# A change to a kernel

A Trainium2 kernel in raw Bass for eight cores. Each change is traced through the code before it is run; then its result is given, and at the end why.

## The inputs

From the reference program:

~~~python
D_MODEL = 1024
BATCH = 8
SEQ = 2048
DEPTH = 2
DEC_BATCH = 128
DEC_SEQ = 1
PAST_LEN = 16384
PAGE_SIZE = 128
D_A = D_MODEL
N_GROUPS_A = 4
CHUNK = 128
D_B = D_MODEL
CONV_W = 3
D_C = D_MODEL
POOL_WINDOWS = (2, 4, 8, 16)
N_GROUPS_C = len(POOL_WINDOWS)
G_C = D_C // N_GROUPS_C
POOL_BUF = max(POOL_WINDOWS) - 1
D_FF = 4 * D_MODEL
N_BRANCH = 3
ALPHA = float((2 * DEPTH) ** 0.25)
BETA = float((8 * DEPTH) ** -0.25)
LN_EPS = 1e-5
IN_SPLITS = (D_A, 2 * D_A, 2 * D_A + D_B, 2 * D_A + 2 * D_B, 2 * D_A + 3 * D_B, 2 * D_A + 3 * D_B + D_C)
D_IN = 2 * D_A + 3 * D_B + D_C + N_BRANCH * D_MODEL
kernel_name = "hybrid_gmlp_conv_pool_decoder_step"
def setup_inputs(seed: int = 0) -> dict:
    key = jax.random.key(seed)
    ks = jax.random.split(key, 24)
    f32 = jnp.float32
    nrm = lambda k, shape, s: (jax.random.normal(k, shape, f32) * s).astype(f32)
    return {
        'x_prompt': nrm(ks[0], (BATCH, SEQ, D_MODEL), 1.0),
        'x_sample': nrm(ks[1], (DEC_BATCH, DEC_SEQ, D_MODEL), 1.0),
        'state_conv': nrm(ks[2], (DEPTH, DEC_BATCH, CONV_W - 1, D_B), 1.0),
        'state_pool': nrm(ks[3], (DEPTH, DEC_BATCH, POOL_BUF, D_C), 1.0),
        'w_in': nrm(ks[4], (DEPTH, D_MODEL, D_IN), D_MODEL ** -0.5),
        'lnv_g': 1.0 + nrm(ks[5], (DEPTH, D_A), 0.02),
        'lnv_b': nrm(ks[6], (DEPTH, D_A), 0.02),
        'w_spatial': nrm(ks[7], (DEPTH, N_GROUPS_A, CHUNK, CHUNK), CHUNK ** -0.5),
        'b_spatial': 1.0 + nrm(ks[8], (DEPTH, N_GROUPS_A, CHUNK), 0.02),
        'w_proj_a': nrm(ks[9], (DEPTH, D_A, D_MODEL), BETA * D_A ** -0.5),
        'conv_w': nrm(ks[10], (DEPTH, CONV_W, D_B), CONV_W ** -0.5),
        'conv_b': nrm(ks[11], (DEPTH, D_B), 0.02),
        'w_proj_b': nrm(ks[12], (DEPTH, D_B, D_MODEL), BETA * D_B ** -0.5),
        'w_pool': nrm(ks[13], (DEPTH, N_GROUPS_C, G_C, G_C), G_C ** -0.5),
        'pool_scale': 0.5 + nrm(ks[14], (DEPTH, D_C), 0.1),
        'w_proj_c': nrm(ks[15], (DEPTH, D_C, D_MODEL), BETA * D_C ** -0.5),
        'w_o': nrm(ks[16], (DEPTH, D_MODEL, D_MODEL), BETA * D_MODEL ** -0.5),
        'ln1_g': 1.0 + nrm(ks[17], (DEPTH, D_MODEL), 0.02),
        'ln1_b': nrm(ks[18], (DEPTH, D_MODEL), 0.02),
        'w_ff1': nrm(ks[19], (DEPTH, D_MODEL, D_FF), D_MODEL ** -0.5),
        'w_ff2': nrm(ks[20], (DEPTH, D_FF, D_MODEL), BETA * D_FF ** -0.5),
        'ln2_g': 1.0 + nrm(ks[21], (DEPTH, D_MODEL), 0.02),
        'ln2_b': nrm(ks[22], (DEPTH, D_MODEL), 0.02),
    }
~~~

## The kernel

This version passes the check below. Parts that the changes do not touch are left out, as marked.

~~~python
import numpy as np
from contextlib import ExitStack
import concourse.bass as bass
import concourse.mybir as mybir
from concourse.bass_utils import run_bass_kernel_spmd
F32 = mybir.dt.float32
BF16 = mybir.dt.bfloat16
AF = mybir.ActivationFunctionType
ALU = mybir.AluOpType
D = 1024
DEPTH = 2
NCORE = 8
SEQ = 2048
NSAMP = 16
NPASS = 2
PT = SEQ // NPASS
SP_ = NSAMP
NTOK = PT + 128
NT128 = PT // 128
WT_S = [(0, 384), (384, 384), (768, 256 + SP_)]
WT_P = [(0, 512), (512, 512)]
ALPHA = float((2 * DEPTH) ** 0.25)
LN_EPS = 1e-5
POOL_W = (2, 4, 8, 16)
HALO = 16
NSLOT = 10
NFA = 4
NFB = 2
C_U, C_V, C_BG, C_CG, C_XB, C_XC, C_GATE = 0, 1024, 2048, 3072, 4096, 5120, 6144
PV_LNVG, PV_LNVB, PV_CW0, PV_CW1, PV_CW2, PV_CB, PV_PS = range(7)
NPV = 7
STEPS = [(l, p) for l in range(DEPTH) for p in range(NPASS)]
NSTEP = len(STEPS)
def has_samples(k):
    return STEPS[k][1] == 0
def n_tiles(k):
    return 9 if has_samples(k) else 8
def blocks(k):
    return WT_S if has_samples(k) else WT_P
def block_tiles(k, w):
    return list(range(3 * w, 3 * w + 3)) if has_samples(k) else list(range(4 * w, 4 * w + 4))
def block_of(k, i):
    return i // 3 if has_samples(k) else i // 4
def next_layer(k):
    l, p = STEPS[k]
    return l + 1 if p == NPASS - 1 and l + 1 < DEPTH else None
def tile_width(i):
    return 128 if i < NT128 else SP_
def merge_items(k):
    return [(jp, jj, w) for jp in range(4) for jj in range(2) for w in range(len(blocks(k)))]
class Counts:
    def __init__(self, nc, es, known):
        self.nc = nc
        self.es = es
        self.known = known
        self.table = {}
        self.sems = {}
        self.n = {}
    def sem(self, name):
        if name not in self.sems:
            self.sems[name] = self.es.enter_context(self.nc.semaphore(name))
        return self.sems[name]
    def up(self, name, *events):
        self.n[name] = self.n.get(name, 0) + 1
        for ev in events:
            self.table[ev] = (name, self.n[name])
        return self.sem(name), 1
    def landed(self, name, *events):
        self.n[name] = self.n.get(name, 0) + 16
        for ev in events:
            self.table[ev] = (name, self.n[name])
        return self.sem(name), 16
    def at(self, *ev):
        return self.known.get(ev, ("unknown", 1))
    def final(self, name):
        return self.known.get(("final", name), ("unknown", 1))
    def put(self, key, place):
        self.table[("place", key)] = place
    def place(self, key):
        return self.known.get(("place", key), 0)
    def close(self):
        for name in self.n:
            self.table[("final", name)] = (name, self.n[name])
        return self.table
class Seq:
    def __init__(self, e, counts):
        self.e = e
        self.counts = counts
        self.seen = {}
    def wait_ge(self, name, value):
        if self.seen.get(name, 0) < value:
            self.seen[name] = value
            self.e.wait_ge(self.counts.sem(name), value)
class Rotor:
    def __init__(self, n):
        self.n = n
        self.held = []
    def take(self, key):
        self.held.append(key)
        i = len(self.held) - 1
        return i % self.n, (self.held[i - self.n] if i >= self.n else None)
class Banks:
    def __init__(self):
        self.age = [0] * 8
        self.held = [None] * 8
        self.n = 0
    def take(self, banks, key):
        self.n += 1
        before = []
        for b in banks:
            self.age[b] = self.n
            if self.held[b] is not None and self.held[b] not in before:
                before.append(self.held[b])
            self.held[b] = key
        return banks[0], before
    def one(self, key):
        return self.take([min(range(8), key=lambda b: (self.age[b], b))], key)
    def two(self, key):
        q = min(range(4), key=lambda q: (max(self.age[2 * q], self.age[2 * q + 1]), q))
        return self.take([2 * q, 2 * q + 1], key)
    def keep(self, b):
        self.age[b] = self.age[b + 1] = 1 << 30
    def release(self, b):
        self.n += 1
        self.age[b] = self.age[b + 1] = self.n
# ... lines 126 to 146 left out
STAGE = stage_order()
STAGE_N = {key: n for n, key in enumerate(STAGE)}
def stage_row(key):
    return STAGE_N[key] % 2
def stage_before(key):
    n = STAGE_N[key]
    return STAGE[n - 2] if n >= 2 else None
def small_order():
    out = {}
    for k in range(NSTEP):
        for kind in ("v", 0, 2):
            for i in range(n_tiles(k)):
                out[(k, kind, i)] = len(out) % 8
    return out
SMALL = small_order()
# ... lines 162 to 184 left out
def write_program(known):
    nc = bass.Bass("TRN2", target_bir_lowering=False)
    es = ExitStack()
    C = Counts(nc, es, known)
    at, up, landed = C.at, C.up, C.landed
    def din(name, shape):
        return nc.dram_tensor(name, list(shape), F32, kind="ExternalInput").ap()
    def dout(name, shape):
        return nc.dram_tensor(name, list(shape), F32, kind="ExternalOutput").ap()
# ... lines 194 to 223 left out
    hx = nc.dram_tensor("hx", [NPASS, 9 * 128, D], F32, kind="Internal").ap()
    w_pp = nc.dram_tensor("w_pp", [DEPTH, D, D], BF16, kind="Internal").ap()
    def sb(name, shape, dt=F32):
        return es.enter_context(nc.sbuf_tensor(name, list(shape), dt))
    R = sb("R", [128, 9, D])
    T = sb("T", [128, 8, NTOK], BF16)
# ... lines 230 to 242 left out
    ident = sb("ident", [128, 128])
    identb = sb("identb", [128, 128], BF16)
    ones = sb("ones", [128, 128])
    maskt = sb("maskt", [128, 128])
# ... lines 247 to 262 left out
    ps = es.enter_context(nc.psum_tensor("ps", [128, 8 * 512], F32))
    hv = B2[:, :].rearrange("p (c t) -> p c t", c=8)
    xb = B2[:, :].rearrange("p (i d) -> p i d", i=9)
    mg = B1[:, 0:8 * NTOK].rearrange("p (c t) -> p c t", c=8)
    av = mg
    xh = B1[:, :].rearrange("p (i d) -> p i d", i=9)
    fold_view = xctm[:, :, :].rearrange("p a d -> p (a d)").rearrange("p (m n) -> p m n", m=8)
    def bank(key, a, n):
        b = C.place(key)
        return ps[:, b * 512 + a:b * 512 + a + n]
    def pv(l, v, c):
        i = (l * NPV + v) * 8 + c
        return pvec[:, i:i + 1]
    def unit(key):
        return ring[:, C.place(key), :, :]
    def dunit(key):
        s = min(C.place(key), NSLOT - 2)
        return ring[:, s:s + 2, :, :].rearrange("p a k n -> p (a k n)").rearrange("p (k n) -> p k n", k=8)
    def pool_state(key):
        return ring[:, C.place(key), :, :].rearrange("p k n -> p (k n)").rearrange("p (h d) -> p h d", h=2)
    def x_source(k, i):
        l, p = STEPS[k]
        if l == 0:
            return x_p[p * PT + i * 128:p * PT + (i + 1) * 128, :]
        return hx[p, i * 128:(i + 1) * 128, :]
    block = es.enter_context(nc.Block())
    @block.gpsimd
    def _(engine):
        q = Seq(engine, C)
        place = [0]
        held = [None] * NSLOT
        def slot(key):
            s = place[0] % NSLOT
            place[0] += 1
            if held[s] is not None:
                q.wait_ge(*at("used", held[s]))
            held[s] = key
            C.put(key, s)
            return s
        def load_unit(key, src):
            s = slot(key)
            engine.dma_start(out=ring[:, s, :, :], in_=src.rearrange("(kc p) n -> p kc n", p=128)).then_inc(
                *landed(f"weights_in_{s}", ("in", key)))
        def load_dunit(key, src):
            place[0] += place[0] % 2
            s = place[0] % NSLOT
            slot(key)
            slot(key)
            C.put(key, s)
            view = ring[:, s:s + 2, :, :].rearrange("p a k n -> p (a k n)").rearrange("p (k n) -> p k n", k=8)
            engine.dma_start(out=view, in_=src.rearrange("(kc p) n -> p kc n", p=128)).then_inc(
                *landed(f"weights_in_{s}", ("in", key)))
        def first_x(i):
            if i < NT128:
                engine.dma_start(out=xb[:, i, :], in_=x_p[i * 128:(i + 1) * 128, :]).then_inc(
                    *landed(f"x_in_{i}", ("xb", 0, i)))
            else:
                q.wait_ge(*at("rows zeroed"))
                engine.dma_start(out=xb[0:SP_, 8, :], in_=x_s[0:SP_, :]).then_inc(*landed(f"x_in_{i}", ("xb", 0, i)))
        def merge_loads(k, br, proj):
            l = STEPS[k][0]
            for jp in range(4):
                if br == 2:
                    q.wait_ge(*at("wpp", l, jp // 2))
                load_unit(("wproj", k, br, jp), proj[l, :, jp * 256:(jp + 1) * 256])
                c0 = C_GATE + br * D + jp * 256
                load_unit(("wgate", k, br, jp), w_in[l, :, c0:c0 + 256])
        def load_dunit_in_two(key, src):
            s = place[0] % NSLOT
            slot(key)
            slot(key)
            C.put(key, s)
            view = ring[:, s:s + 2, :, :].rearrange("p a k n -> p (a k n)").rearrange("p (k n) -> p k n", k=8)
            for n in range(2):
                engine.dma_start(out=view[:, :, n * 256:(n + 1) * 256],
                                 in_=src[:, n * 256:(n + 1) * 256].rearrange("(kc p) n -> p kc n", p=128)).then_inc(
                    *landed(f"weights_in_{s + n}", ("in", key, n)))
        first_x(0)
        for k in range(NSTEP):
# ... lines 342 to 380 left out
            for g in range(4):
# ... lines 382 to 389 left out
                if g == 1 and k + 1 < NSTEP:
                    q.wait_ge(*at("branch done", k, 2))
                    for i in range(n_tiles(k + 1)):
                        if STEPS[k + 1][0] > 0:
                            q.wait_ge(*at("stored", k - 1, i))
                        engine.dma_start(out=xb[:, i, :], in_=x_source(k + 1, i)).then_inc(
                            *landed(f"x_in_{i}", ("xb", k + 1, i)))
    @block.tensor
    def _(engine):
        q = Seq(engine, C)
        banks = Banks()
        def one(key):
            b, before = banks.one(key)
            for old in before:
                q.wait_ge(*at("taken", old))
            C.put(key, b)
            return b
        def two(key):
            b, before = banks.two(key)
            for old in before:
                q.wait_ge(*at("taken", old))
            C.put(key, b)
            return b
        def accumulate(out, pairs):
            n = len(pairs)
            for m, (a, b) in enumerate(pairs):
                ins = engine.matmul(out, a, b, start=m == 0, stop=m == n - 1)
            return ins
        def columns(b, a, n):
            return ps[:, b * 512 + a:b * 512 + a + n]
        def transpose_x(i):
            b = one(("xt", i))
            pt = ps[:, b * 512:(b + 1) * 512].bitcast(BF16)
            q.wait_ge(*at("setup"))
            q.wait_ge(*at("xb", 0, i))
            for c in range(8):
                ins = engine.transpose(pt[:, c * 128:(c + 1) * 128], xb[:, i, c * 128:(c + 1) * 128], identb[:, :])
            ins.then_inc(*up("pe_transposed", ("xt", i)))
        def transpose_rows(key, src):
            b = two(key)
            for c in range(8):
                ins = engine.transpose(columns(b, c * 128, 128), src[:, c * 128:(c + 1) * 128], ident[:, :])
            ins.then_inc(*up("pe_transposed", ("transposed", key)))
        def v_half(k, i, h, b):
            key = ("v", k, i)
            q.wait_ge(*at("x in T", k, i))
            if k == 0 and i < 4:
                q.wait_ge(*at("x in T low", k, i))
            wv = dunit(("wv", k, h))
            if k == 0 and h == 0:
                for n in range(2):
                    q.wait_ge(*at("in", ("wv", k, h), n))
                    ins = accumulate(columns(b, n * 256, 256),
                                     [(T[:, kc, i * 128:(i + 1) * 128], wv[:, kc, n * 256:(n + 1) * 256])
                                      for kc in range(8)])
                ins.then_inc(*up("pe_v", (key, h), *([("used", ("wv", k, h))] if i == n_tiles(k) - 1 else [])))
                return
            q.wait_ge(*at("in", ("wv", k, h)))
            ev = [(key, h)] + ([("used", ("wv", k, h))] if i == n_tiles(k) - 1 else [])
            accumulate(columns(b + h, 0, 512),
                       [(T[:, kc, i * 128:(i + 1) * 128], wv[:, kc, :]) for kc in range(8)]).then_inc(
                *up("pe_v", *ev))
        def v_tile(k, i, b=None):
            if b is None:
                b = two(("v", k, i))
                v_half(k, i, 0, b)
            else:
                banks.release(b)
            v_half(k, i, 1, b)
        def layer_sums(l):
            b = one(("sums", l))
            q.wait_ge(*at("masked", l))
            engine.matmul(columns(b, 0, 512), ones[:, :], stage[:, stage_row(("lcw", l)), 0:512], start=True,
                          stop=True).then_inc(*up("pe_sums", ("sums", l)))
        def conv_state(l):
            q.wait_ge(*at("conv state", l))
            transpose_rows(("cst", l), stage[:, stage_row(("cst", l)), :])
        def w_stationary(key, wkey, cc, src, k, w, sem, *ev):
            t0, n = blocks(k)[w]
            b = one(key)
            q.wait_ge(*at("in", wkey))
            wu = unit(wkey)
            accumulate(columns(b, 0, n),
                       [(wu[:, kc, cc * 128:(cc + 1) * 128], src[:, kc, t0:t0 + n]) for kc in range(8)]).then_inc(
                *up(sem, key, *ev))
        def merge(k, br):
            items = merge_items(k)
            nw = len(blocks(k))
            for t in range(len(items) + 2):
                if t < len(items):
# ... lines 480 to 491 left out
        def fold(k, h, m):
            wc = dunit(("wc", k, h))
            g, kk = m // 2, m % 2
            b = one(("fold", k, h, m))
            q.wait_ge(*at("wpT", k))
            q.wait_ge(*at("in", ("wc", k, h)))
            ev = [("used", ("wc", k, h))] if m == 7 else []
            accumulate(columns(b, 0, 512),
                       [(wpT[:, g * 2 + dd, kk * 128:(kk + 1) * 128], wc[:, g * 2 + dd, :]) for dd in range(2)]
                       ).then_inc(*up("pe_fold", ("fold", k, h, m), *ev))
        def x_stationary(key, wkeys, src, i, sem, *ev):
            b = two(key)
            for h in range(2):
                q.wait_ge(*at("in", wkeys[h]))
                wh = dunit(wkeys[h])
                ins = accumulate(columns(b + h, 0, 512),
                                 [(src[:, kc, i * 128:(i + 1) * 128], wh[:, kc, :]) for kc in range(8)])
            ins.then_inc(*up(sem, key, *ev))
        def pool_tile(k, i):
            l, p = STEPS[k]
# ... lines 512 to 515 left out
            q.wait_ge(*at("pool consts"))
            cur = xccar[:, :] if i == NT128 - 1 else xctm[:, C.place(("xc", k, i)), :]
            first = i == 0 and p == 0
            if i == 0:
                prev = xccar[:, :]
            else:
                prev = xccar[:, :] if i == NT128 else xctm[:, C.place(("xc", k, i - 1)), :]
            if i == NT128:
                q.wait_ge(*at("in", ("spool", k)))
                st = pool_state(("spool", k))
            for cc in range(8):
                g = cc // 2
                o = columns(b, cc * 128, n)
                cs = slice(cc * 128, (cc + 1) * 128)
                if i < NT128:
                    ins = engine.matmul(o, cur[:, cs], bands[:, g * 3 + (1 if first else 0), :], start=True, stop=first)
                    if not first:
                        ins = engine.matmul(columns(b, cc * 128, HALO), prev[:, cs], bands[:, g * 3 + 2, 0:HALO],
                                            start=False, stop=True)
                else:
                    engine.matmul(o, st[:, 0, cs], selb[:, 0, g, :], start=True, stop=False)
                    engine.matmul(o, st[:, 1, cs], selb[:, 1, g, :], start=False, stop=False)
                    ins = engine.matmul(o, cur[:, cs], i8wb[:, g, :], start=False, stop=True)
            ins.then_inc(*up("pe_pool", key, *([("used", ("spool", k))] if i == NT128 else [])))
        def ff1(k, g, j, w):
            for i in block_tiles(k, w):
                q.wait_ge(*at("h in T", k, i))
            ev = [("used", ("wf1", k, g, j // 2))] if j % 2 == 1 and w == len(blocks(k)) - 1 else []
            w_stationary(("f1", k, g, j, w), ("wf1", k, g, j // 2), j % 2, T, k, w, "pe_f1", *ev)
        def ff2(k, g, i):
            key = ("f2", k, g, i)
            pair = k == NSTEP - 1 and g == 3
            b = two(key)
            qs = (2, 3) if pair else (g,)
            for qq in qs:
                q.wait_ge(*at("squared", k, qq, block_of(k, i)))
            for h in range(2):
                pairs = []
                for qq, src in zip(qs, (av, hv)):
                    q.wait_ge(*at("in", ("wf2", k, qq, h)))
                    wf = dunit(("wf2", k, qq, h))
                    pairs += [(src[:, kc, i * 128:(i + 1) * 128], wf[:, kc, :]) for kc in range(8)]
                ev = [("used", ("wf2", k, qq, h)) for qq in qs] if i == n_tiles(k) - 1 else []
                accumulate(columns(b + h, 0, 512), pairs).then_inc(*up("pe_f2", (key, h), *ev))
        for k in range(NSTEP):
            l, p = STEPS[k]
            nt, nw = n_tiles(k), len(blocks(k))
            if k == 0:
                early = {}
                for i in range(3):
                    transpose_x(i)
                    early[i] = two(("v", 0, i))
                    banks.keep(early[i])
                    v_half(0, i, 0, early[i])
                transpose_x(3)
                for i in range(9):
                    if 5 <= i + 2 < 9:
                        transpose_x(i + 2)
                    v_tile(0, i, early.get(i))
                    if i == 2:
                        transpose_x(4)
                    if i == 7:
                        layer_sums(0)
            else:
                for i in range(nt):
                    v_tile(k, i)
            for cp in range(4):
                if k == 0 and cp == 1:
                    conv_state(0)
                if has_samples(k) and cp == 1:
                    q.wait_ge(*at("xhs", k))
                    transpose_rows(("xhs", k), stage[:, stage_row(("xhs", k)), :])
                if has_samples(k) and cp == 2:
                    q.wait_ge(*at("vn", k))
                    transpose_rows(("cvs", k), zsf[:, :, :].rearrange("p c t -> p (c t)"))
                for cc in range(2):
                    c = cp * 2 + cc
                    g = c // 2
                    for w in range(nw):
                        ev = [("used", ("wu", k, cp))] if cc == 1 and w == nw - 1 else []
                        w_stationary(("u", k, c, w), ("wu", k, cp), cc, T, k, w, "pe_u", *ev)
                        b = one(("sp", k, c, w))
                        tl = block_tiles(k, w)
                        q.wait_ge(*at("xh", k, tl[-1]))
                        q.wait_ge(*at("layer consts", l))
                        for i in tl:
                            if i < NT128:
                                ins = engine.matmul(columns(b, (i - tl[0]) * 128, 128), xh[:, i, c * 128:(c + 1) * 128],
                                                    WsT[:, g, :], start=True, stop=True)
                            else:
                                ins = engine.matmul(columns(b, (i - tl[0]) * 128, SP_), xh[:, 8, c * 128:(c + 1) * 128],
                                                    WsS[:, g, :], start=True, stop=True)
                        ins.then_inc(*up("pe_spatial", ("sp", k, c, w)))
            merge(k, 0)
            if p == 0:
# ... lines 611 to 613 left out
            for cp in range(4):
                if next_layer(k) and cp == 2:
                    layer_sums(next_layer(k))
                for cc in range(2):
                    c = cp * 2 + cc
                    for w in range(nw):
                        for kind in ("cg", "xb", "bg"):
                            ev = [("used", ("w" + kind, k, cp))] if cc == 1 and w == nw - 1 else []
                            w_stationary((kind, k, c, w), ("w" + kind, k, cp), cc, T, k, w, "pe_conv", *ev)
# ... lines 623 to 638 left out
            for t in range(nt):
                q.wait_ge(*at("merged", k, block_of(k, t)))
                ev = [("used", ("wo", k, h)) for h in range(2)] if t == nt - 1 else []
                x_stationary(("wos", k, t), [("wo", k, h) for h in range(2)], mg, t, "pe_wo", *ev)
            for w in range(nw):
                for j in range(8):
                    ff1(k, 0, j, w)
            for g in range(4):
                if g > 0:
                    for j in range(8):
                        for w in range(nw):
                            ff1(k, g, j, w)
                if k == NSTEP - 1 and g == 2:
                    continue
                for i in range(nt):
                    ff2(k, g, i)
    @block.scalar
    def _(engine):
        q = Seq(engine, C)
        rows = Rotor(NFA)
        xrows = Rotor(4)
        def f_row(key):
            s, old = rows.take(key)
            if old is not None:
                q.wait_ge(*at("fa free", old))
            C.put(("fa", key), s)
            return s
        def x_row(key):
            s, old = xrows.take(key)
            if old is not None and old[0] == "hrow" and old[2] == 0:
                q.wait_ge(*at("x row free", old))
            C.put(key, s)
            return s
        def to_stage(key, src, n=128):
            old = stage_before(key)
            if old is not None:
                q.wait_ge(*at("stage free", old))
            return engine.activation(out=stage[0:n, stage_row(key), :], in_=src, func=AF.Copy)
        def transposed_x(i):
            b = C.place(("xt", i))
            q.wait_ge(*at("xt", i))
            pt = ps[:, b * 512:(b + 1) * 512].bitcast(BF16)
            if i < 4:
                engine.activation(out=T[:, 4:8, i * 128:(i + 1) * 128],
                                  in_=pt.rearrange("p (c t) -> p c t", c=8)[:, 4:8, :],
                                  func=AF.Copy).then_inc(*up("act_x_in_T", ("x in T", 0, i)))
                return
            engine.activation(out=T[:, :, i * 128:(i + 1) * 128], in_=pt.rearrange("p (c t) -> p c t", c=8),
                              func=AF.Copy).then_inc(*up("act_x_in_T", ("x in T", 0, i), ("taken", ("xt", i))))
        def v_root(k, i):
            s = SMALL[(k, "v", i)]
            q.wait_ge(*at("v stats", k, i))
            q.wait_ge(*at("setup"))
            engine.activation(out=sm[:, s, 0:1], in_=mv[:, s, 1:2], func=AF.Sqrt, bias=epsb[:, :],
                              scale=1.0).then_inc(*up("act_root", ("v root", k, i)))
        def v_norm(k, i):
            key = ("v", k, i)
            s = SMALL[(k, "v", i)]
            q.wait_ge(*at("v scale", k, i))
            ev = [("taken", key)] if i < 8 else []
            engine.activation(out=xh[:, i, :], in_=bank(key, 0, 1024), func=AF.Identity, bias=sm[:, s, 2:3],
                              scale=sm[:, s, 1:2]).then_inc(*up("act_xh", ("xh", k, i), *ev))
            if i == 8:
                skey = ("xhs", k)
                if stage_before(skey):
                    q.wait_ge(*at("stage free", stage_before(skey)))
                engine.activation(out=stage[:, stage_row(skey), :], in_=bank(key, 0, 1024), func=AF.Identity,
                                  bias=sm[:, s, 2:3], scale=sm[:, s, 1:2]).then_inc(
                    *up("act_xh", ("xhs", k), ("taken", key)))
        def merge(k, br):
            for t, (jp, jj, w) in enumerate(merge_items(k)):
                n = blocks(k)[w][1]
                key = ("gate", k, br, t)
                s = f_row(key)
                q.wait_ge(*at(*key))
                engine.activation(out=fa[:, s, 0:n], in_=bank(key, 0, n), func=AF.Sigmoid).then_inc(
                    *up("act_gate", ("sigmoid", k, br, t), ("taken", key)))
        def fold(k, h, m):
            key = ("fold", k, h, m)
            if h == 1:
                q.wait_ge(*at("wpp", STEPS[k][0], 0))
            q.wait_ge(*at(*key))
            engine.activation(out=fold_view[:, m, :], in_=bank(key, 0, 512), func=AF.Copy).then_inc(
                *up("act_fold", ("folded", k, h, m), ("taken", key)))
        def norm_sums(k, gi, i):
            s = SMALL[(k, gi, i)]
            q.wait_ge(*at("summed", k, gi, i))
            engine.activation(out=sm[:, s, 2:3], in_=stat[:, s, 0:1], func=AF.Identity, scale=-1.0 / D).then_inc(
                *up("act_norm", ("mean", k, gi, i)))
            q.wait_ge(*at("mean", k, gi, i))
            engine.activation(out=mv[:, s, 1:2], in_=stat[:, s, 0:1], func=AF.Identity, bias=epsd[:, :],
                              scale=sm[:, s, 2:3]).then_inc(*up("act_norm", ("centre", k, gi, i)))
            x = x_row(("hrow", k, gi, i))
            engine.activation(out=xctm[:, x, :], in_=R[:, i, :], func=AF.Square, accum_out=stat[:, s, 1:2]).then_inc(
                *up("act_norm", ("squares", k, gi, i)))
        def norm_root(k, gi, i):
            s = SMALL[(k, gi, i)]
            q.wait_ge(*at("squares", k, gi, i))
            engine.activation(out=sm[:, s, 0:1], in_=stat[:, s, 1:2], func=AF.Sqrt, bias=mv[:, s, 1:2],
                              scale=1.0).then_inc(*up("act_norm", ("root", k, gi, i)))
        def half(k, i):
            q.wait_ge(*at("normed", k, 0, i))
            engine.activation(out=xctm[:, C.place(("hrow", k, 0, i)), :], in_=R[:, i, :], func=AF.Copy).then_inc(
                *up("act_half", ("half", k, i)))
        def relu(k, g, j, w):
            n = blocks(k)[w][1]
            key = ("f1", k, g, j, w)
            s = f_row(key)
            q.wait_ge(*at(*key))
            engine.activation(out=fa[:, s, 0:n], in_=bank(key, 0, n), func=AF.Relu).then_inc(
                *up("act_relu", ("relu", k, g, j, w)))
        for k in range(NSTEP):
# ... lines 751 to 768 left out
            if has_samples(k):
# ... lines 770 to 773 left out
                for c in range(8):
                    ev = [("vn", k), ("taken", key), ("stage free", key)] if c == 7 else []
                    engine.activation(out=zsf[:, c, 0:SP_], in_=bank(key, c * 128, SP_), func=AF.Identity,
                                      bias=pv(l, PV_LNVB, c), scale=pv(l, PV_LNVG, c)).then_inc(*up("act_vn", *ev))
                key = ("cvs", k)
                q.wait_ge(*at("transposed", key))
                to_stage(key, ps[0:SP_, C.place(key) * 512:C.place(key) * 512 + 1024], SP_).then_inc(
                    *up("act_rows", ("rows", key), ("taken", key)))
            merge(k, 0)
            if p == 0:
# ... lines 784 to 786 left out
            for c in range(8):
                for w in range(nw):
# ... lines 789 to 792 left out
                    q.wait_ge(*at(*key))
                    engine.activation(out=fa[:, s, 0:n], in_=bank(key, 0, n), func=AF.Copy).then_inc(
                        *up("act_cg", ("c gate", k, c, w), ("taken", key)))
                    q.wait_ge(*at("z", k, c, w))
                    zi = C.place(("z", k, c, w))
                    engine.activation(out=fa[:, s, 0:mm], in_=zbuf[:, zi, 0:mm], func=AF.Identity,
                                      bias=pv(l, PV_CB, c), scale=pv(l, PV_CW0, c)).then_inc(
                        *up("act_tap", ("tap", k, c, w)))
                    if mm < n:
                        q.wait_ge(*at("z sample", k, c))
                        engine.activation(out=fa[:, s, mm:n], in_=zsb[:, c, :, 0], func=AF.Identity,
                                          bias=pv(l, PV_CB, c), scale=pv(l, PV_CW0, c)).then_inc(
                            *up("act_tap", ("tap sample", k, c)))
# ... lines 806 to 810 left out
            for t in range(nt + 1):
                if t == 1:
                    key = ("cro", k)
                    q.wait_ge(*at("transposed", key))
                    to_stage(key, ps[0:SP_ + 2, C.place(key) * 512:C.place(key) * 512 + 1024], SP_ + 2).then_inc(
                        *up("act_rows", ("rows", key), ("taken", key)))
                if t < nt:
                    key = ("xcp", k, t)
# ... lines 819 to 825 left out
                    q.wait_ge(*at(*key))
                    engine.activation(out=cur, in_=bank(key, 0, 1024), func=AF.Copy).then_inc(
                        *up("act_xc", ("xc", k, t), *([] if extra else [("taken", key)])))
                    if extra:
                        to_stage(("xco", k), bank(key, 0, 1024)).then_inc(
                            *up("act_rows", ("rows", ("xco", k)), ("taken", key)))
                if t >= 1:
                    i = t - 1
# ... lines 834 to 837 left out
                    engine.activation(out=hv[:, :, i * 128:i * 128 + n],
                                      in_=bank(key, 0, 1024).rearrange("p (c t) -> p c t", c=8)[:, :, 0:n],
                                      func=AF.Copy).then_inc(*up("act_pooled", ("taken", key), *ev))
            merge(k, 2)
            end = nt - 1
# ... lines 843 to 869 left out
    def _(engine):
# ... lines 871 to 878 left out
        engine.memset(R[:, 8, :], 0.0)
        engine.memset(xb[:, 8, :], 0.0).then_inc(*up("dve_setup", ("rows zeroed",)))
        engine.tensor_copy(out=identb[:, :], in_=ident[:, :]).then_inc(*up("dve_setup", ("setup",)))
        def v_stats(k, i):
            key = ("v", k, i)
            s = SMALL[(k, "v", i)]
            b = C.place(key)
            for h in range(2):
                q.wait_ge(*at(key, h))
                engine.bn_stats(out=stat[:, s, h * 6:(h + 1) * 6], in_=ps[:, (b + h) * 512:(b + h + 1) * 512]).then_inc(
                    *up("dve_v", ("v halves", k, i)))
            q.wait_ge(*at("v halves", k, i))
            engine.bn_aggr(out=mv[:, s, :], in_=stat[:, s, :]).then_inc(*up("dve_v", ("v stats", k, i)))
        def v_scale(k, i):
            s = SMALL[(k, "v", i)]
            q.wait_ge(*at("v root", k, i))
            engine.reciprocal(out=sm[:, s, 1:2], in_=sm[:, s, 0:1]).then_inc(*up("dve_v", ("v recip", k, i)))
            q.wait_ge(*at("v recip", k, i))
            engine.scalar_tensor_tensor(out=sm[:, s, 2:3], in0=mv[:, s, 0:1], scalar=-1.0, in1=sm[:, s, 1:2],
                                        op0=ALU.mult, op1=ALU.mult).then_inc(*up("dve_v", ("v scale", k, i)))
        def masks(l):
            st = stage[:, stage_row(("lcw", l)), 0:512].rearrange("p (g t) -> p g t", g=4)
            q.wait_ge(*at("layer loads", l))
            q.wait_ge(*at("mask"))
            for g in range(4):
                ins = engine.tensor_tensor(out=st[:, g, :], in0=st[:, g, :], in1=maskt[:, :], op=ALU.mult)
            ins.then_inc(*up("dve_layer", ("masked", l)))
            q.wait_ge(*at("masked", l))
            engine.tensor_copy(out=WsT[:, :, :], in_=st)
            for g in range(4):
                engine.tensor_scalar(out=WsS[:, g, :], in0=ident[:, 0:SP_], scalar1=ws00[:, g:g + 1], scalar2=None,
                                     op0=ALU.mult)
        def layer_sums(l):
# ... lines 912 to 915 left out
            for c in range(8):
                g = c // 2
                engine.scalar_tensor_tensor(out=Bias2[:, c, :], in0=bank(key, g * 128, 128), scalar=pv(l, PV_LNVB, c),
                                            in1=bs3[:, g, :], op0=ALU.mult, op1=ALU.add)
                ins = engine.scalar_tensor_tensor(out=Bias2s[:, c:c + 1], in0=ws00[:, g:g + 1],
                                                  scalar=pv(l, PV_LNVB, c), in1=bs0[:, g:g + 1],
                                                  op0=ALU.mult, op1=ALU.add)
            ins.then_inc(*up("dve_layer", ("layer consts", l), ("taken", key), ("stage free", ("lcw", l)),
                             ("stage free", ("lcb", l))))
        def conv_state(l):
            key = ("cst", l)
            q.wait_ge(*at("transposed", key))
            for c in range(8):
                ins = engine.tensor_copy(out=zsb[:, c, :, 0:2],
                                         in_=bank(key, c * 128, 2 * SP_).rearrange("p (b k) -> p b k", k=2))
            ins.then_inc(*up("dve_layer", ("taken", key), ("stage free", key)))
        def f_row(key):
            s, _old = frows.take(key)
            return s
        def merge(k, br):
            for t, (jp, jj, w) in enumerate(merge_items(k)):
                t0, n = blocks(k)[w]
                j = jp * 2 + jj
                key = ("proj", k, br, t)
                s = C.place(("fa", ("gate", k, br, t)))
                q.wait_ge(*at("sigmoid", k, br, t))
                q.wait_ge(*at(*key))
                ev = [("taken", key), ("fa free", ("gate", k, br, t))]
                if br == 0:
                    engine.tensor_tensor(out=mg[:, j, t0:t0 + n], in0=fa[:, s, 0:n], in1=bank(key, 0, n),
# ... lines 946 to 967 left out
        def fold(k, h, m):
            key = ("fold", k, h, m)
            if h == 1:
                q.wait_ge(*at("wpp", STEPS[k][0], 0))
            q.wait_ge(*at(*key))
            engine.tensor_copy(out=fold_view[:, m, :], in_=bank(key, 0, 512)).then_inc(
                *up("dve_fold", ("folded", k, h, m), ("taken", key)))
        def conv_block(k, c, w):
            l, p = STEPS[k]
            t0, n = blocks(k)[w]
            m = min(n, PT - t0)
            s = C.place(("fa", ("cg", k, c, w)))
            zi, _old = zrows.take((k, c, w))
            C.put(("z", k, c, w), zi)
            xkey = ("xb", k, c, w)
            q.wait_ge(*at("c gate", k, c, w))
            q.wait_ge(*at(*xkey))
            engine.tensor_tensor(out=zbuf[:, zi, 2:2 + m], in0=fa[:, s, 0:m], in1=bank(xkey, 0, m), op=ALU.mult).then_inc(
                *up("dve_z", ("z body", k, c, w), *([("taken", xkey)] if m == n else [])))
            if w > 0:
                zp, mp = (zi - 1) % 3, blocks(k)[w - 1][1]
# ... lines 989 to 1001 left out
            if m < n:
                engine.tensor_tensor(out=zsb[:, c, :, 2], in0=fa[:, s, m:n], in1=bank(xkey, m, n - m),
                                     op=ALU.mult).then_inc(*up("dve_z", ("z sample", k, c), ("taken", xkey)))
                q.wait_ge(*at("z sample", k, c))
                engine.tensor_copy(out=zsf[:, c, 0:SP_], in_=zsb[:, c, :, 2]).then_inc(
# ... lines 1007 to 1029 left out
            engine.tensor_tensor(out=hv[:, c, t0:t0 + n], in0=fa[:, s, 0:n], in1=bank(bkey, 0, n), op=ALU.mult).then_inc(
                *up("dve_conv", ("taken", bkey), ("fa free", ("cg", k, c, w)), *ev))
        def norm_sum(k, gi, i):
            key = ("wos", k, i) if gi == 0 else ("f2", k, 3, i)
            s = SMALL[(k, gi, i)]
            acc = stat[:, s, 0:1]
            if gi == 0:
                q.wait_ge(*at("R", k, i))
                q.wait_ge(*at(*key))
                engine.scalar_tensor_tensor(out=R[:, i, :], in0=R[:, i, :], scalar=ALPHA, in1=bank(key, 0, 1024),
                                            op0=ALU.mult, op1=ALU.add, accum_out=acc).then_inc(
                    *up("dve_norm", ("summed", k, gi, i), ("taken", key)))
            else:
                q.wait_ge(*at("added", k, 1 if k == NSTEP - 1 else 2, i))
                q.wait_ge(*at(key, 1))
                engine.scalar_tensor_tensor(out=R[:, i, :], in0=bank(key, 0, 1024), scalar=1.0, in1=R[:, i, :],
                                            op0=ALU.mult, op1=ALU.add, accum_out=acc).then_inc(
                    *up("dve_norm", ("summed", k, gi, i), ("taken", key)))
        def norm_center(k, gi, i):
            s = SMALL[(k, gi, i)]
            key = ("ln", k, gi, i)
            if i < 2 and gi == 0:
                q.wait_ge(*at("stage free", stage_before(key)))
            q.wait_ge(*at("ln in", STEPS[k][0]))
            q.wait_ge(*at("mean", k, gi, i))
            engine.scalar_tensor_tensor(out=stage[:, stage_row(key), :], in0=R[:, i, :], scalar=sm[:, s, 2:3],
                                        in1=lnbc[:, gi, :], op0=ALU.add, op1=ALU.mult).then_inc(
                *up("dve_norm", ("centered", k, gi, i)))
        def norm_scale(k, gi, i):
            s = SMALL[(k, gi, i)]
            key = ("ln", k, gi, i)
            q.wait_ge(*at("root", k, gi, i))
            engine.reciprocal(out=sm[:, s, 1:2], in_=sm[:, s, 0:1]).then_inc(*up("dve_norm", ("recip", k, gi, i)))
            q.wait_ge(*at("recip", k, gi, i))
            engine.scalar_tensor_tensor(out=R[:, i, :], in0=stage[:, stage_row(key), :], scalar=sm[:, s, 1:2],
                                        in1=lnbc[:, gi + 1, :], op0=ALU.mult, op1=ALU.add).then_inc(
                *up("dve_norm", ("normed", k, gi, i), ("stage free", key)))
        def product(k, g, j, w):
            t0, n = blocks(k)[w]
            key = ("f1", k, g, j, w)
            s = C.place(("fa", key))
            out = hv if k == NSTEP - 1 and g == 3 else av
            q.wait_ge(*at("relu", k, g, j, w))
            ev = [("squared", k, g, w)] if j == 7 else []
            engine.tensor_tensor(out=out[:, j, t0:t0 + n], in0=fa[:, s, 0:n], in1=bank(key, 0, n), op=ALU.mult).then_inc(
                *up("dve_square", ("taken", key), ("fa free", key), *ev))
        for k in range(NSTEP):
            l, p = STEPS[k]
            nt, nw = n_tiles(k), len(blocks(k))
            if k == 0:
                for i in range(4):
                    key = ("xt", i)
                    q.wait_ge(*at(*key))
                    q.wait_ge(*at("x in T", 0, i))
                    pt = ps[:, C.place(key) * 512:(C.place(key) + 1) * 512].bitcast(BF16)
                    engine.tensor_copy(out=T[:, 0:4, i * 128:(i + 1) * 128],
                                       in_=pt.rearrange("p (c t) -> p c t", c=8)[:, 0:4, :]).then_inc(
                        *up("dve_x_in_T", ("x in T low", 0, i), ("taken", key)))
                for i in range(9):
                    v_stats(0, i)
                    v_scale(0, i)
                    if i == 6:
                        masks(0)
                    if i == 7:
                        layer_sums(0)
            else:
                for t in range(nt + 1):
                    if t < nt:
                        v_stats(k, t)
                    if t >= 1:
                        v_scale(k, t - 1)
            for c in range(8):
                if k == 0 and c == 2:
                    conv_state(0)
                for w in range(nw):
                    t0, n = blocks(k)[w]
                    m = min(n, PT - t0)
                    skey, ukey = ("sp", k, c, w), ("u", k, c, w)
                    f = f_row(skey)
                    q.wait_ge(*at(*skey))
                    nb = m // 128
                    engine.scalar_tensor_tensor(out=fb[:, f, 0:m].rearrange("p (j t) -> p j t", j=nb),
                                                in0=bank(skey, 0, m).rearrange("p (j t) -> p j t", j=nb),
                                                scalar=pv(l, PV_LNVG, c),
                                                in1=Bias2[:, c:c + 1, :].to_broadcast([128, nb, 128]),
                                                op0=ALU.mult, op1=ALU.add).then_inc(
                        *up("dve_spatial", *([("taken", skey), ("spatial", k, c, w)] if m == n else [])))
                    if m < n:
                        engine.scalar_tensor_tensor(out=fb[:, f, m:n], in0=bank(skey, m, n - m),
                                                    scalar=pv(l, PV_LNVG, c),
                                                    in1=Bias2s[:, c:c + 1].to_broadcast([128, SP_]),
                                                    op0=ALU.mult, op1=ALU.add).then_inc(
                            *up("dve_spatial", ("taken", skey), ("spatial", k, c, w)))
                    q.wait_ge(*at("spatial", k, c, w))
                    q.wait_ge(*at(*ukey))
                    engine.tensor_tensor(out=hv[:, c, t0:t0 + n], in0=fb[:, f, 0:n], in1=bank(ukey, 0, n),
                                         op=ALU.mult).then_inc(
                        *up("dve_spatial", ("taken", ukey), *([("branch", k, 0, w)] if c == 7 else [])))
            if p == 0:
                pool_weights(k)
# ... lines 1130 to 1171 left out
            for g in range(4):
# ... lines 1173 to 1178 left out
                for i in range(nt):
                    key = ("f2", k, g, i)
                    q.wait_ge(*at(key, 1))
                    if g == 0:
                        q.wait_ge(*at("normed", k, 0, i))
                        engine.scalar_tensor_tensor(out=R[:, i, :], in0=R[:, i, :], scalar=ALPHA, in1=bank(key, 0, 1024),
                                                    op0=ALU.mult, op1=ALU.add).then_inc(
                            *up("dve_residual", ("taken", key), ("added", k, g, i)))
                    else:
                        q.wait_ge(*at("added", k, g - 1, i))
                        engine.tensor_tensor(out=R[:, i, :], in0=R[:, i, :], in1=bank(key, 0, 1024), op=ALU.add).then_inc(
                            *up("dve_residual", ("taken", key), ("added", k, g, i)))
            pair = k == NSTEP - 1
            for t in range(nt + 1):
# ... lines 1193 to 1201 left out
    def _(engine):
        q = Seq(engine, C)
        def stage_load(key, dst, src, sem, *ev):
            old = stage_before(key)
            if old is not None:
                q.wait_ge(*at("stage free", old))
            engine.dma_start(out=dst, in_=src).then_inc(*landed(sem, *ev))
        def layer_loads(l):
            kw, kb = ("lcw", l), ("lcb", l)
            stage_load(kw, stage[:, stage_row(kw), 0:512], wsT_d[l, :, :], "layer_in")
            stage_load(kb, stage[:, stage_row(kb), 0:512], bsbc_d[l, :, :], "layer_in")
            engine.dma_start(out=ws00[:, :], in_=ws00_d[l, :, :]).then_inc(*landed("layer_in"))
            engine.dma_start(out=bs0[:, :], in_=bs0_d[l, :, :]).then_inc(*landed("layer_in", ("layer loads", l)))
        def conv_load(l):
            key = ("cst", l)
            stage_load(key, stage[0:2 * SP_, stage_row(key), :],
                       sconv[l, 0:SP_, :, :].rearrange("b k d -> (b k) d"), "conv_state_in", ("conv state", l))
        def row_out(key, out, n0, n1, *ev):
            q.wait_ge(*at("rows", key))
            engine.dma_start(out=out, in_=stage[n0:n1, stage_row(key), :]).then_inc(
                *landed(f"stage_out_{stage_row(key)}", *ev))
        def load_R(k, i):
            engine.dma_start(out=R[:, i, :], in_=x_source(k, i)).then_inc(*landed(f"residual_in_{i}", ("R", k, i)))
        def x_to_T(k, i):
            q.wait_ge(*at("xb", k, i))
            engine.dma_start_transpose(out=T[:, :, i * 128:(i + 1) * 128], in_=xb[:, i, :]).then_inc(
                *landed(f"T_in_{i}", ("x in T", k, i)))
        def h_to_T(k, i):
            q.wait_ge(*at("half", k, i))
            q.wait_ge(*at("x read", k, block_of(k, i)))
            engine.dma_start_transpose(out=T[:, :, i * 128:(i + 1) * 128],
                                       in_=xctm[:, C.place(("hrow", k, 0, i)), :]).then_inc(
                *landed(f"T_in_{i}", ("h in T", k, i), ("x row free", ("hrow", k, 0, i))))
        engine.dma_start(out=ident[:, :], in_=c_ident).then_inc(*landed("ident_in", ("ident",)))
        for k in range(NSTEP):
            l, p = STEPS[k]
            nt = n_tiles(k)
            if k == 0:
                q.wait_ge(*at("xb", 0, 2))
                engine.dma_start(out=maskt[:, :], in_=c_mask).then_inc(*landed("mask_in", ("mask",)))
                engine.dma_start(out=pvec[:, :], in_=pvec_d).then_inc(*landed("pvec_in", ("pvec",)))
# ... lines 1243 to 1320 left out
def build_nc():
    _first, known = write_program({})
    nc, again = write_program(known)
    assert again == known
    return nc
_CACHE = {}
def _get_nc():
    if "nc" not in _CACHE:
        _CACHE["nc"] = build_nc()
    return _CACHE["nc"]
# ... lines 1331 to 1376 left out
~~~

## The check

Each version is built for the chip and then run in the instruction-level simulator with its race detector on. The run must end, and the outputs must be finite and agree with the reference within bounds. A version can fail by a data race, a semaphore race, a deadlock, NaN or inf, wrong values, a read of memory that it has not written, or a refusal by the build. The simulator fills memory that was never written with NaN and refuses most reads of bytes that still belong to an earlier tile.

## Change 1, to the kernel above

~~~diff
--- before.py
+++ after.py
@@ -681,7 +681,7 @@
             if i < 4:
                 engine.activation(out=T[:, 4:8, i * 128:(i + 1) * 128],
                                   in_=pt.rearrange("p (c t) -> p c t", c=8)[:, 4:8, :],
-                                  func=AF.Copy).then_inc(*up("act_x_in_T", ("x in T", 0, i)))
+                                  func=AF.Copy).then_inc(*up("act_x_in_T", ("x in T", 0, i), ("taken", ("xt", i))))
                 return
             engine.activation(out=T[:, :, i * 128:(i + 1) * 128], in_=pt.rearrange("p (c t) -> p c t", c=8),
                               func=AF.Copy).then_inc(*up("act_x_in_T", ("x in T", 0, i), ("taken", ("xt", i))))
@@ -1080,11 +1080,10 @@
                 for i in range(4):
                     key = ("xt", i)
                     q.wait_ge(*at(*key))
-                    q.wait_ge(*at("x in T", 0, i))
                     pt = ps[:, C.place(key) * 512:(C.place(key) + 1) * 512].bitcast(BF16)
                     engine.tensor_copy(out=T[:, 0:4, i * 128:(i + 1) * 128],
                                        in_=pt.rearrange("p (c t) -> p c t", c=8)[:, 0:4, :]).then_inc(
-                        *up("dve_x_in_T", ("x in T low", 0, i), ("taken", key)))
+                        *up("dve_x_in_T", ("x in T low", 0, i)))
                 for i in range(9):
                     v_stats(0, i)
                     v_scale(0, i)
~~~

### Trace

1. Hunks, in order.
 - Hunk 1, ScalarE `transposed_x`, `i < 4`: the increment of `act_x_in_T` now also records `("taken", ("xt", i))`. The copied range stays `T[:, 4:8, ...]` from chunks 4 to 7 of the PSUM bank.
 - Hunk 2, VectorE, `k == 0`, `range(4)`: the wait `q.wait_ge(*at("x in T", 0, i))` goes. The copy of chunks 0 to 3 into `T[:, 0:4, ...]` stays, and its increment of `dve_x_in_T` records only `("x in T low", 0, i)`.

2. Names and counts. `("taken", ("xt", i))` still has one recorder, so `at` finds it, now as a value of `act_x_in_T` rather than `dve_x_in_T`. Each instruction still increments once, so no semaphore total changes. No cycle is added: a wait was removed, and the ScalarE copy waits only on `("xt", i)`. Deadlock is closed by these facts.

3. Does the SBUF side still hold? ScalarE writes `T[:, 4:8]` and VectorE writes `T[:, 0:4]`, which are disjoint. `v_half` waits for `"x in T"` and, under `if k == 0 and i < 4`, for `"x in T low"`. The readers of T are therefore ordered after both writers.

4. Removed wait. Before, VectorE read the bank only after ScalarE had finished with it. Now both wait only for `("xt", i)`, raised by the last of eight PE transposes. Is there another order between the two reads? ScalarE's `q.wait_ge(*at("xt", i))` and VectorE's `q.wait_ge(*at(*key))` pass on the same increment, and neither copy waits on the other.
 The tile is `ps[:, b * 512:(b + 1) * 512].bitcast(BF16)`: 1024 bf16, 2048 bytes, one bank on all 128 partitions. VectorE reads bytes 0 to 1023 and ScalarE bytes 1024 to 2047 of that bank. The Trainium skill's PSUM page says two engines on one bank × quadrant at once raise `PSUM_COLLISION`, reads against reads and disjoint columns included. That is a bank conflict with nothing ordering it, for i = 0, 1, 2 and 3.

5. Moved event. Who reuses these banks, and is VectorE finished by then? Run `Banks` by hand, with n as the age.
 - n=1: `xt 0` takes bank 0. n=2: `two(("v",0,0))` takes banks 2 and 3, then `keep`.
 - n=3: `xt 1` takes bank 1. n=4: `v 1` takes 4 and 5, kept.
 - n=5: `xt 2` takes bank 6. n=6: `v 2` compares pair 0 (age 3) with pair 3 (age 5), takes banks 0 and 1, kept.
 - n=7: `transpose_x(3)` takes bank 7, age 0.

6. Reuse of banks 0 and 1 at n=6 waits on `taken` for xt 0 and xt 1, which now means ScalarE only. Before it, however, PE ran `v_half(0, 0, 0, ...)` and `v_half(0, 1, 0, ...)`, each with `q.wait_ge(*at("x in T low", k, i))`. VectorE's reads of both banks are finished, so this reuse is ordered.

7. The loop `for i in range(9)`. Trips 0, 1 and 2 call `banks.release` on pairs 2, 4 and 0 at n = 8, 9 and 10. At the end of trip 2, `transpose_x(4)` takes the oldest bank, 6 (age 5). Its old holder is xt 2, and `v_half(0, 2, 0, ...)` already waited for low 2. This one is ordered too.

8. Trip 3: `if 5 <= i + 2 < 9` holds, so `transpose_x(5)` runs before `v_tile(0, 3, ...)`. Ages are 10, 10, 8, 8, 9, 9, 11 and 7, so it takes bank 7, held by xt 3. PE waits for `("taken", ("xt", 3))`, now ScalarE's copy of chunks 4 to 7. The wait for `"x in T low"` with i = 3 sits in `v_half(0, 3, ...)`, after `transpose_x(5)`. The other waits there, `setup` and `("xb", 0, 5)`, say nothing of VectorE's copy.
 The transposes of xt 5 thus overwrite all of bank 7, chunks 0 to 3 included, while VectorE's read of xt 3 may still be open. This is a write-after-read on the same bytes.

9. Later trips: xt 6 to xt 8 use the whole-tile ScalarE copy with its own `taken`, which is unchanged. Operand legality is unchanged: bf16 reads from PSUM on both engines. The left-out parts of the listing do not stand between these lines.

10. Weighing. The first fault met is the unordered pair of reads by ScalarE and VectorE in xt 0's bank, open on every trip to 3. The second is bank 7, rewritten by PE at xt 5 without waiting for VectorE's read of xt 3. Both are accesses to the same PSUM that nothing orders. Wrong values could follow only if the timing overlapped, while the detector judges the missing order. The forecast is a data race.

Verdict before the run: it fails with a data race (chance of passing: 4 in 100).

### Result

The version failed with a data race.

~~~text
PsumBankConflict: PSUM bank conflict (core 0): DVE READ(ps) and the earlier Activation READ(ps) both use PSUM bank 0, partitions 0-31, and nothing orders them: the earlier instruction is Activation instruction #1 and engine DVE is only synchronized with Activation instructions through #0.
Prior Instruction I-16306 : ACT Activation out=[dt.bfloat16@T_set+4608:[[9216, 128], [1152, 4], [1, 128]]] in=[dt.bfloat16@ps_set+512:[[8192, 128], [1, 512]], 0, 1, 0] func=ActivationFunctionType.Copy  update:S[act_x_in_T]++1
Current Instruction I-19380 : DVE TensorCopy out=[dt.bfloat16@T_set:[[9216, 128], [1152, 4], [1, 128]]] in=[dt.bfloat16@ps_set:[[8192, 128], [1, 512]]]  update:S[dve_x_in_T]++1
~~~

## Trying a fix

Step 4 found this: in bank 0, DVE's read at `ps_set` and ACT's prior read at `ps_set+512` lack order. Making ScalarE wait for `"x in T low"` supplies it, keeps both moves of the change, and makes its `taken` cover both reads, closing step 8's bank 7 too.

~~~diff
--- before.py
+++ after.py
@@ -680,4 +680,5 @@
             pt = ps[:, b * 512:(b + 1) * 512].bitcast(BF16)
             if i < 4:
+                q.wait_ge(*at("x in T low", 0, i))
                 engine.activation(out=T[:, 4:8, i * 128:(i + 1) * 128],
                                   in_=pt.rearrange("p (c t) -> p c t", c=8)[:, 4:8, :],
~~~

VectorE reads each of the four banks first, ScalarE second, and PE reuses the bank only after ScalarE's increment. The new risk is a cycle, but VectorE's copy waits only for `("xt", i)`, and its later `v_stats` work follows all four copies as before. No count or total changes, since each instruction still increments once. ScalarE's call order is in left-out lines, but the old opposite wait imposed similar limits on it, so a pass is very likely. Chance of passing: 94 in 100.

The patched version passed the check.

The pass confirms that the added wait orders both reads in every `xt` bank for i < 4; the patched version was not run on a chip. It cures the fault. It gives up the overlap of the two copies, but keeps `taken` on ScalarE and VectorE free of ScalarE. That no cycle arises rested partly on ScalarE's left-out call order. Restoring VectorE's wait and its `taken` would also do, at the cost of the change. No run tested the bank 7 rewrite alone.

## Why change 1 failed

The deciding rule is in the Trainium skill's PSUM page: two engines on one bank × quadrant need an order, reads against reads and disjoint columns included. Before the change, VectorE's wait for `"x in T"` gave that order, and its later `taken` covered both readers. That page measured ScalarE-read with VectorE-read raising `PSUM_COLLISION` on 20 of 20 executes when the streams overlapped, with mostly wrong data. This kernel on a chip is not run.

The trace in hindsight. The forecast was right. Step 4 decided it, and step 5 put xt 0 in bank 0.

Step 9's claim that the left-out parts do not stand between these lines cannot be checked, since ScalarE's calls of `transposed_x` are themselves left out. The bank ages in steps 5, 7 and 8 recount correctly.

The failing run settles only the bank 0 conflict. The second fault of step 8, xt 5 rewriting bank 7 before VectorE's read of xt 3 is known to be done, was not reached. In the patched version ScalarE's copy follows VectorE's, so its `taken` stands for both reads and that fault is gone by the code as well.

To carry over. When a change drops a wait between two engines that use one PSUM bank, check for an order by bank and quadrant, not by bytes; two reads count. When a "taken" event moves to one of two readers, check that the other reader is also ordered before the rewrite, by a wait of its own, by an earlier wait, or through the reader that holds the event.
